# A change to a kernel

A Trainium2 kernel in Tile for eight cores. Each change is traced through the code before it is run; then its result is given, and at the end why.

## The inputs

From the reference program:

~~~python
D_MODEL = 1024
BATCH = 1
SEQ = 512
DEPTH = 1
HEAD_DIM = 128
HEADS_PER_GROUP = 4
DILATED_GROUPS = ((128, 1), (512, 4), (2048, 16))
N_GROUPS = 3
N_ATTN_HEADS = N_GROUPS * HEADS_PER_GROUP
ATTN_QKV_WIDTH = N_ATTN_HEADS * HEAD_DIM
ATTN_OUT_WIDTH = HEADS_PER_GROUP * HEAD_DIM
BAND_BLOCK = 128
LRU_WIDTH = D_MODEL
LRU_HEADS = 4
LRU_HEAD_DIM = LRU_WIDTH // LRU_HEADS
CONV_WIDTH = 4
LRU_C = 8.0
D_FF = 2816
REL_BUCKETS = 32
REL_MAX_DISTANCE = 2048
NORM_EPS = 1e-6
N_BRANCHES = 2
W_IN_COLS = 3 * ATTN_QKV_WIDTH + 2 * LRU_WIDTH + N_BRANCHES * D_MODEL
kernel_name = "hybrid_dilated_attn_rglru_macaron"
_drawn_inputs = setup_float32
def setup_float32(seed: int = 0) -> dict:
    key = jax.random.key(0)
    ks = jax.random.split(key, 32)
    f32 = jnp.float32
    def w(k, shape, fan_in):
        return jax.random.normal(k, shape, f32) * (fan_in ** -0.5)
    def gain(k):
        return 1.0 + 0.05 * jax.random.normal(k, (DEPTH, D_MODEL), f32)
    a0 = jax.random.uniform(ks[20], (DEPTH, LRU_WIDTH), f32, 0.9, 0.999)
    s = a0 ** (1.0 / LRU_C)
    a_param = jnp.log(s) - jnp.log1p(-s)
    return {
        "x": jax.random.normal(ks[0], (BATCH, SEQ, D_MODEL), f32),
        "ffn1_norm_pre": gain(ks[1]),
        "ffn1_norm_post": gain(ks[2]),
        "ffn1_w_gate": w(ks[3], (DEPTH, D_MODEL, D_FF), D_MODEL),
        "ffn1_w_up": w(ks[4], (DEPTH, D_MODEL, D_FF), D_MODEL),
        "ffn1_w_down": w(ks[5], (DEPTH, D_FF, D_MODEL), D_FF),
        "mix_norm_pre": gain(ks[6]),
        "mix_norm_post": gain(ks[7]),
        "w_in": w(ks[8], (DEPTH, D_MODEL, W_IN_COLS), D_MODEL),
        "rel_bias_table": 0.2 * jax.random.normal(ks[9], (REL_BUCKETS, N_ATTN_HEADS), f32),
        "conv_w": w(ks[10], (DEPTH, CONV_WIDTH, LRU_WIDTH), CONV_WIDTH),
        "conv_b": 0.02 * jax.random.normal(ks[11], (DEPTH, LRU_WIDTH), f32),
        "lru_w_x": w(ks[12], (DEPTH, LRU_HEADS, LRU_HEAD_DIM, LRU_HEAD_DIM), LRU_HEAD_DIM),
        "lru_b_x": 0.02 * jax.random.normal(ks[13], (DEPTH, LRU_HEADS, LRU_HEAD_DIM), f32),
        "lru_w_a": w(ks[14], (DEPTH, LRU_HEADS, LRU_HEAD_DIM, LRU_HEAD_DIM), LRU_HEAD_DIM),
        "lru_b_a": 0.02 * jax.random.normal(ks[15], (DEPTH, LRU_HEADS, LRU_HEAD_DIM), f32),
        "lru_a_param": a_param,
        "w_attn_branch": w(ks[16], (DEPTH, ATTN_OUT_WIDTH, D_MODEL), ATTN_OUT_WIDTH),
        "w_rec_branch": w(ks[17], (DEPTH, LRU_WIDTH, D_MODEL), LRU_WIDTH),
        "w_out": w(ks[18], (DEPTH, D_MODEL, D_MODEL), D_MODEL),
        "ffn2_norm_pre": gain(ks[21]),
        "ffn2_norm_post": gain(ks[22]),
        "ffn2_w_gate": w(ks[23], (DEPTH, D_MODEL, D_FF), D_MODEL),
        "ffn2_w_up": w(ks[24], (DEPTH, D_MODEL, D_FF), D_MODEL),
        "ffn2_w_down": w(ks[25], (DEPTH, D_FF, D_MODEL), D_FF),
    }
def setup_float32(seed=0):
    import zlib
    import numpy as np
    out = dict(_drawn_inputs(seed))
    spreads = {}
    factors = {'lru_b_x': 8.0, 'lru_b_a': 8.0, 'ffn2_norm_post': 3.566}
    for name, (base, spread) in spreads.items():
        noise = np.random.default_rng([zlib.crc32(name.encode()), seed]).standard_normal(out[name].shape)
        drawn = base * np.exp(spread * noise) if base else spread * noise
        out[name] = __import__('jax').numpy.asarray(drawn.astype(out[name].dtype))
    for name, factor in factors.items():
        out[name] = (out[name] * factor).astype(out[name].dtype)
    return out
def setup_inputs():
    return {k: jnp.asarray(v).astype(jnp.bfloat16) for k, v in setup_float32(0).items()}
~~~

## The kernel

This version passes the check below. Parts that the changes do not touch are left out, as marked.

~~~python
import math
import numpy as np
import ml_dtypes
import concourse.bass as bass
from concourse import mybir
BF = mybir.dt.bfloat16
F32 = mybir.dt.float32
AF = mybir.ActivationFunctionType
ALU = mybir.AluOpType
AX = mybir.AxisListType
G8 = [list(range(8))]
ALL = ("core_a", "core_b", "hbm")
D = 1024
KT = 8
T = 256
NCH = 2
FF = 352
FT = [(0, 128), (128, 128), (256, 96)]
EPS = 1e-6
MASK = -1.0e30
DEPTH = 3
WARM = 26
FILL = 0.7
L0N = 640
L1N = 384
LN = L0N + 2 * L1N
# ... lines 27 to 45 left out
def _bucket(dist):
    dist = np.asarray(dist)
    nf = np.maximum(dist, 1).astype(np.float64)
    large = 16 + np.floor(np.log(nf / 16) / math.log(2048 / 16) * 16 + 1e-9).astype(np.int64)
    large = np.minimum(large, 31)
    return np.where(dist < 16, dist, large)
def _onehot():
    e = np.zeros((33, LN + 1), np.float32)
    for i in range(L0N + 1):
        d = 385 - i
        e[int(_bucket(d)) if 0 <= d <= 128 else 32, i] = 1.0
    for g, step in ((1, 2), (2, 8)):
        dil = 4 if g == 1 else 16
        for i in range(L1N):
            n = 256 - i
            ok = n >= 0 and n % step == 0 and n // step <= 128
            e[int(_bucket(n // step * dil)) if ok else 32, 1 + L0N + (g - 1) * L1N + i] = 1.0
    return e.astype(ml_dtypes.bfloat16)
def kernel(tc, ins, outs):
    nc = tc.nc
    out = outs[0]
    PE, ACT, DVE, POOL, SP = nc.tensor, nc.scalar, nc.vector, nc.gpsimd, nc.sync
# ... lines 68 to 78 left out
    scratch = nc.dram_tensor("bias_lines", [128, LN], BF)
    pid = SP.partition_id()
    par = SP.snap(pid % 2)
    opp = SP.snap(1 - par)
    hd = SP.snap(pid // 2)
    vpid = DVE.partition_id()
    vpar = DVE.snap(vpid % 2)
    def dram(ap2, offset, dims):
        return bass.AP(ap2, offset, dims)
    from contextlib import ExitStack
    with ExitStack() as es:
        W = es.enter_context(tc.sbuf_pool(name="weights", bufs=1))
        A = es.enter_context(tc.sbuf_pool(name="acts", bufs=1))
        K = es.enter_context(tc.sbuf_pool(name="work", bufs=2))
        PSA = es.enter_context(tc.psum_pool(name="psa", bufs=3))
        PSF = es.enter_context(tc.psum_pool(name="psf", bufs=1))
        PSB = es.enter_context(tc.psum_pool(name="psb", bufs=1))
        PSX = es.enter_context(tc.psum_pool(name="psx", bufs=2))
        def psa(shape, dt=F32, name="psa_t"):
            return PSA.tile(shape, dt, name=name, tag="a")
        def psx(shape, dt=F32, name="psx_t"):
            return PSX.tile(shape, dt, name=name, tag="x")
        x = ins["x"]
        xt = [A.tile([128, D], BF, name=f"xt{i}") for i in range(4)]
        for i in range(2):
            SP.dma_start(out=xt[i][:], in_=x[0, i * 128:(i + 1) * 128, :])
        ident = W.tile([128, 128], BF, name="ident")
        ACT.dma_start(out=ident[:], in_=c_ident[:, :])
        g1b = W.tile([128, KT], BF, name="g1b")
        ACT.dma_start(out=g1b[:], in_=ins["ffn1_norm_pre"][0, :].rearrange("(k p) -> p k", p=128), allow_slow_non_contiguous=True)
        g1T = W.tile([128, KT], F32, name="g1T")
        warm = W.tile([128, 256], BF, name="warm")
        recent = []
        hold = []
        def bulk(dst, src):
            d = SP.dma_start(out=dst, in_=src)
            for m in hold:
                tc.add_manual_dep(d.ins, m.ins.name, mybir.DependencyInfo(mybir.DependencyClass.Sync, mybir.DependencyReason.DATA), reason="leaves the queue to the exchanges")
            hold.clear()
            if len(recent) >= DEPTH:
                tc.add_manual_dep(d.ins, recent[-DEPTH].ins.name, mybir.DependencyInfo(mybir.DependencyClass.Sync, mybir.DependencyReason.DATA), reason="bounded load queue")
            recent.append(d)
        def load_ffn(n):
            wg = W.tile([128, KT, FF], BF, name=f"wg{n}", tag="wg")
            wu = W.tile([128, KT, FF], BF, name=f"wu{n}", tag="wu")
            wd = W.tile([128, 3, D], BF, name=f"wd{n}", tag="wd")
# ... lines 125 to 135 left out
        GN = ("ffn1_norm_post", "mix_norm_pre", "mix_norm_post", "ffn2_norm_pre", "ffn2_norm_post")
        mmat = W.tile([128, 128], F32, name="mmat")
        gin = W.tile([4, 5, 256], BF, name="gin")
        selt = W.tile([4, 128], BF, name="selt")
        lwx = W.tile([128, 2, 128], BF, name="lwx")
        lwa = W.tile([128, 2, 128], BF, name="lwa")
        cw = W.tile([128, 2, 4], BF, name="cw")
        cb = W.tile([128, 2], BF, name="cb")
        lv = W.tile([128, 3], BF, name="lv")
        def small_m():
            POOL.dma_start(out=mmat[:], in_=c_m[:, :])
            POOL.dma_start(out=selt[:], in_=c_sel[:, :])
            for i, n in enumerate(GN):
                POOL.dma_start(out=gin[:, i, :], in_=ins[n][0, :].rearrange("(q c) -> q c", q=4))
        def small_l():
            POOL.dma_start(out=lwx[:], in_=ins["lru_w_x"][0, 0, :, :].rearrange("(o p) f -> p o f", p=128))
            POOL.dma_start(out=lwa[:], in_=ins["lru_w_a"][0, 0, :, :].rearrange("(o p) f -> p o f", p=128))
            for o in range(2):
                POOL.dma_start(out=cw[:, o, :], in_=ins["conv_w"][0, :, o * 128:(o + 1) * 128].rearrange("j p -> p j"), allow_slow_non_contiguous=True)
            POOL.dma_start(out=cb[:], in_=ins["conv_b"][0, :].rearrange("(o p) -> p o", p=128), allow_slow_non_contiguous=True)
            POOL.dma_start(out=lv[:, 0:1], in_=ins["lru_b_x"][0, :, :].rearrange("o p -> p o"), allow_slow_non_contiguous=True)
            POOL.dma_start(out=lv[:, 1:2], in_=ins["lru_b_a"][0, :, :].rearrange("o p -> p o"), allow_slow_non_contiguous=True)
            POOL.dma_start(out=lv[:, 2:3], in_=ins["lru_a_param"][:, :].rearrange("o p -> p o"), allow_slow_non_contiguous=True)
        oh = W.tile([33, LN], BF, name="oh")
        SP.dma_start(out=oh[:, 0:L0N], in_=c_oh[:, bass.ds(opp, L0N)])
        SP.dma_start(out=oh[:, L0N:LN], in_=c_oh[:, L0N + 1:LN + 1])
        tab = W.tile([33, 3], BF, name="tab")
        DVE.memset(tab[:], MASK)
        for g in range(3):
            SP.dma_start(out=tab[0:32, g:g + 1], in_=ins["rel_bias_table"][:, bass.ds(hd + g * 4, 1)], allow_slow_non_contiguous=True)
        xrow = []
        for c in range(NCH):
            t = A.tile([128, 256], BF, name=f"xrow{c}")
            SP.dma_start(out=t[:], in_=x[0, bass.ds(pid * 32 + c * T, 32), :].rearrange("a (q c) -> (a q) c", q=4))
            xrow.append(t)
        w_in = ins["w_in"]
        wq = W.tile([128, KT, 3, 128], BF, name="wq")
        wk = W.tile([128, KT, 3, 128], BF, name="wk")
        wv = W.tile([128, KT, 3, 128], BF, name="wv")
        wl = W.tile([128, KT, 5, 128], BF, name="wl")
        def load_col(dst, off, n=128):
            src = w_in[0, :, bass.ds(off, n)].rearrange("(k p) f -> p k f", p=128)
            for lo in range(0, KT, 4):
                bulk(dst[:, lo:lo + 4], src[:, lo:lo + 4])
        load_col(wl[:, :, 0:2, :].rearrange("p k o f -> p k (o f)"), hd * 256 + 4608, 256)
        for g in range(3):
            load_col(wq[:, :, g, :], hd * 128 + g * 512)
            load_col(wk[:, :, g, :], hd * 128 + (1536 + g * 512))
        for g in range(3):
            load_col(wv[:, :, g, :], hd * 128 + (3072 + g * 512))
        load_col(wl[:, :, 2, :], pid * 128 + 5632)
        load_col(wl[:, :, 3, :], pid * 128 + 6656)
        load_col(wl[:, :, 4, :], pid * 128 + 7680)
        waT = W.tile([128, 4, 128], BF, name="waT")
        wrT = W.tile([128, KT, 128], BF, name="wrT")
        wo = W.tile([128, D], BF, name="wo")
        steps = {}
        def step(name, prio, cost, deps, fn):
            steps[name] = (prio, cost, deps, fn)
        def emit_all():
            done, t = {}, 0.0
            left = dict(steps)
            while left:
                best, soon = None, None
                for n, (prio, cost, deps, fn) in left.items():
                    if any(d not in done for d in deps):
                        continue
                    ready = max([done[d] + lat for d, lat in deps.items()], default=0.0)
                    if ready <= t:
                        if best is None or prio < left[best][0]:
                            best = n
                    elif soon is None or ready < soon:
                        soon = ready
                if best is None:
                    assert soon is not None, list(left)
                    n = int((soon - t) * FILL / 0.13)
                    fill = PSB.tile([128, 1024], F32, name="fill", tag="s") if n else None
# ... lines 213 to 220 left out
        mhalf = W.tile([128, 1], F32, name="mhalf")
        def rstd_of(ms_ap, eps, name, scale=1.0):
            v = K.tile([128, 1], F32, name="v_" + name, tag="rs_v", bufs=4)
            DVE.tensor_scalar(out=v[:], in0=ms_ap, scalar1=scale, scalar2=eps, op0=ALU.mult, op1=ALU.add)
            r = K.tile([128, 1], F32, name="r_" + name, tag="rs_r" + name, bufs=1)
            POOL.tensor_tensor(out=r[:], in0=v[:], in1=mhalf[:], op=ALU.pow)
            return r
        def eng_copy(i, o, a):
            if i % 2 == 0:
                return DVE.tensor_copy(out=o, in_=a)
            return ACT.copy(out=o, in_=a)
        bias = W.tile([128, 896], BF, name="bias")
        dg = W.tile([128, 2, 4, 128], BF, name="dg")
        sm = W.tile([128, 12], F32, name="sm")
        cwf = W.tile([128, 8], F32, name="cwf")
        xrs = A.tile([128, 2, 3 + 512], BF, name="xrs")
        hs = A.tile([128, 512], F32, name="hs")
        kT0 = A.tile([128, 512], BF, name="kT0")
        kT12 = A.tile([128, 2, 256], BF, name="kT12")
        v0 = A.tile([128, 4, 128], BF, name="v0")
        v12 = A.tile([128, 2, 256], BF, name="v12")
        line = K.tile([128, LN], BF, name="line", tag="line", bufs=1)
        def s_warm():
            DVE.memset(warm[:], 0.0)
            POOL.memset(mhalf[:], -0.5)
            pw = psa([128, 512], name="pw")
            for _ in range(WARM):
                PE.matmul(out=pw[:, 0:256], lhsT=warm[:, 0:128], rhs=warm[:], start=True, stop=True)
        def s_gains(i):
            for n in GN[i:i + 1]:
                pgn = psx([128, 256], name="pgn")
                PE.matmul(out=pgn[:], lhsT=selt[:], rhs=gin[:, i, :], start=True, stop=True)
                t = W.tile([128, 256], BF, name="gr_" + n)
                ACT.activation(out=t[:], in_=pgn[:], func=AF.Copy, scale=0.5 if n.startswith("ffn") and n.endswith("post") else 1.0)
                gr[n] = t
        def s_lines(k):
            lo, n, g = ((0, 512, 0), (512, 128, 0), (L0N, L1N, 1), (L0N + L1N, L1N, 2))[k]
            pl = psx([128, 512], name="pl")
            PE.matmul(out=pl[:, 0:n], lhsT=tab[:, g:g + 1].to_broadcast([33, 128]), rhs=oh[:, lo:lo + n], start=True, stop=True)
            ACT.copy(out=line[:, lo:lo + n], in_=pl[:, 0:n])
            if k == 3:
                POOL.dma_start(out=scratch[:, :], in_=line[:])
        def s_bias():
            sc = scratch[:, :]
            POOL.dma_start(out=bias[:, 0:384], in_=bass.AP(sc.tensor, 256, [[LN - 2, 128], [1, 384]]))
            for g in range(2):
                POOL.dma_start(out=bias[:, 384 + g * 256:640 + g * 256], in_=bass.AP(sc.tensor, L0N + g * L1N + 128, [[LN - 1, 128], [1, 256]]))
        def s_taps():
            POOL.tensor_copy(out=cwf[:], in_=cw[:].rearrange("p o j -> p (o j)"))
            for o in range(2):
                for j in range(4):
                    POOL.tensor_scalar(out=dg[:, o, j, :], in0=ident[:], scalar1=cwf[:, o * 4 + j:o * 4 + j + 1], scalar2=None, op0=ALU.mult)
            POOL.memset(xrs[:, :, 0:3], 0.0)
        def s_lruc1():
            DVE.tensor_copy(out=sm[:, 0:2], in_=cb[:])
            DVE.tensor_scalar(out=sm[:, 2:4], in0=lv[:, 0:2], scalar1=0.5, scalar2=None, op0=ALU.mult)
            DVE.tensor_copy(out=sm[:, 6:7], in_=lv[:, 2:3])
            DVE.tensor_scalar(out=sm[:, 7:8], in0=sm[:, 6:7], scalar1=-1.0, scalar2=0.0, op0=ALU.mult, op1=ALU.max)
            ACT.activation(out=sm[:, 8:9], in_=sm[:, 6:7], func=AF.Abs)
            ACT.activation(out=sm[:, 9:10], in_=sm[:, 8:9], func=AF.Exp, scale=-1.0)
            DVE.tensor_scalar(out=sm[:, 10:11], in0=sm[:, 9:10], scalar1=1.0, scalar2=None, op0=ALU.add)
            ACT.activation(out=sm[:, 11:12], in_=sm[:, 10:11], func=AF.Ln)
        def s_lruc2():
            ACT.activation(out=sm[:, 6:7], in_=sm[:, 7:8], func=AF.Tanh)
            DVE.tensor_scalar(out=sm[:, 10:11], in0=sm[:, 10:11], scalar1=-1.0, scalar2=None, op0=ALU.add)
            DVE.tensor_tensor(out=sm[:, 9:10], in0=sm[:, 9:10], in1=sm[:, 10:11], op=ALU.subtract)
            DVE.tensor_tensor(out=sm[:, 9:10], in0=sm[:, 9:10], in1=sm[:, 11:12], op=ALU.add)
            DVE.tensor_tensor(out=sm[:, 9:10], in0=sm[:, 9:10], in1=sm[:, 7:8], op=ALU.add)
            DVE.tensor_scalar(out=sm[:, 4:5], in0=sm[:, 9:10], scalar1=-4.0, scalar2=None, op0=ALU.mult)
            DVE.tensor_scalar(out=sm[:, 5:6], in0=sm[:, 9:10], scalar1=4.0, scalar2=None, op0=ALU.mult)
            DVE.tensor_scalar(out=sm[:, 11:12], in0=sm[:, 9:10], scalar1=-8.0, scalar2=None, op0=ALU.mult)
        class C:
            pass
        cs = []
        for c in range(NCH):
            z = C()
            z.c, z.h = c, xrow[c]
            cs.append(z)
        def open_collective(z, bufs):
            with tc.collective(replica_groups=G8, shared_outs=[b[:] for b in bufs], sems=len(bufs), stream=f"c{z.c}") as cc:
                cc.wait_entry_barrier(synchronizes=[b[:] for b in bufs])
            z.cc, z.sem = cc, dict(zip([id(b) for b in bufs], cc.sems))
        def s_norm0a(z):
            z.u1 = A.tile([128, KT, T], BF, name=f"u1_{z.c}", tag=f"uu{z.c}")
            xs = xt[2 * z.c:2 * z.c + 2]
            ss = [K.tile([128, 1], F32, name="ss0", tag="ss", bufs=4) for t in range(2)]
            junk = [K.tile([128, D], BF, name="junk", tag="junk", bufs=2) for t in range(2)]
            ACT.activation(out=junk[0][:], in_=xs[0][:], func=AF.Square, accum_out=ss[0][:])
            DVE.tensor_tensor_reduce(out=junk[1][:], in0=xs[1][:], in1=xs[1][:], scale=1.0, scalar=0.0, op0=ALU.mult, op1=ALU.add, accum_out=ss[1][:])
            if z.c == 0:
                DVE.tensor_copy(out=g1T[:], in_=g1b[:])
            r = [rstd_of(ss[t][:], EPS, f"x{t}", scale=1.0 / D) for t in range(2)]
            z.xn = []
            for t in range(2):
                xn = K.tile([128, D], BF, name="xn", tag="xn", bufs=2)
                DVE.tensor_scalar(out=xn[:], in0=xs[t][:], scalar1=r[t][:], scalar2=None, op0=ALU.mult)
                z.xn.append(xn)
        def s_norm0b(z, t):
            ut, xn = z.u1, z.xn[t]
            pt = psx([128, KT, 128], BF, name="pt0")
            for k in range(KT):
                PE.transpose(out=pt[:, k, :], in_=xn[:, k * 128:(k + 1) * 128], identity=ident[:])
            DVE.tensor_tensor(out=ut[:, 0:5, t * 128:(t + 1) * 128], in0=pt[:, 0:5, :], in1=g1b[:, 0:5].unsqueeze(2).to_broadcast([128, 5, 128]), op=ALU.mult)
            for k in range(5, KT):
                ACT.activation(out=ut[:, k, t * 128:(t + 1) * 128], in_=pt[:, k, :], func=AF.Copy, scale=g1T[:, k:k + 1])
        def s_up(z, w, rhs, j, part):
            wg, wu, wd = w()
            if j == 0 and part == 0:
                z.ht = K.tile([128, 3, T], BF, name="ht", tag=f"ht{z.c}", bufs=1)
            o, m = FT[j]
            if part == 0:
                z.pg = psa([128, 2, T], name="pg")
            pg = z.pg
            i, ww = part, (wg, wu)[part]
            for k in range(KT):
                PE.matmul(out=pg[0:m, i, :], lhsT=ww[:, k, o:o + m], rhs=rhs(k), start=(k == 0), stop=(k == KT - 1))
            if part == 0:
                return
            th = K.tile([128, T], F32, name="th", tag="th")
            ACT.activation(out=th[0:m, :], in_=pg[0:m, 0, :], func=AF.Tanh, scale=0.5)
            v = K.tile([128, T], F32, name="sv", tag="sv")
            DVE.scalar_tensor_tensor(out=v[0:m, :], in0=th[0:m, :], scalar=1.0, in1=pg[0:m, 0, :], op0=ALU.add, op1=ALU.mult)
            DVE.tensor_tensor(out=z.ht[0:m, j, :].rearrange("p (t s a) -> p s t a", s=8, t=2), in0=v[0:m, :].rearrange("p (s t a) -> p s t a", s=8, t=2),
                              in1=pg[0:m, 1, :].rearrange("p (s t a) -> p s t a", s=8, t=2), op=ALU.mult)
        def send_rows(z, t):
            z.inc += z.cc.remote_dma_broadcast_einops(
                z.recv[t * 64:(t + 1) * 64, :, :], z.part[:, t, :], remote_sem=z.sem[id(z.recv)],
                rearrange="R (S a) (q c) -> S (a q) R c", sizes={"c": 256, "a": 16})
            if t == 1:
                z.cc.wait_inc(z.sem[id(z.recv)], z.inc, acquire=[z.recv[:]])
        def s_down(z, w, t):
            wg, wu, wd = w()
            if t == 0:
                z.part = K.tile([128, 2, D], BF, name="part", tag=f"part{z.c}", bufs=1)
                z.inc = 0
            for n in range(2):
                pd = psa([128, 512], name="pd")
                for j, (o, m) in enumerate(FT):
                    PE.matmul(out=pd[:], lhsT=z.ht[0:m, j, t * 128:(t + 1) * 128], rhs=wd[0:m, j, n * 512:(n + 1) * 512], start=(j == 0), stop=(j == 2))
                eng_copy(n, z.part[:, t, n * 512:(n + 1) * 512], pd[:])
            send_rows(z, t)
        def row_sq(z, src):
            junk = K.tile([128, 256], BF, name="junk2", tag="junk2", bufs=1)
            z.ss = K.tile([128, 1], F32, name="ss1", tag=f"ss{z.c}", bufs=2)
            ACT.activation(out=junk[:], in_=src, func=AF.Square, accum_out=z.ss[:])
        def row_rstd(z, eps):
            pm = psx([128, 1], name="pm")
            PE.matmul(out=pm[:], lhsT=mmat[:], rhs=z.ss[:], start=True, stop=True)
            return rstd_of(pm[:], eps, f"n{z.c}")
        def s_fold(z):
            z.pf = PSF.tile([128, 256], F32, name="pf", tag="pf")
            for r in range(8):
                PE.matmul(out=z.pf[:], lhsT=ident[:], rhs=z.recv[:, r, :], start=(r == 0), stop=(r == 7))
            row_sq(z, z.pf[:])
        def s_post(z, gpost, last):
            z.r1 = row_rstd(z, 4 * EPS)
        def s_post2(z, gpost, last):
            r1 = z.r1
            tmp = K.tile([128, 256], F32, name="ptmp", tag="ptmp", bufs=1)
            DVE.scalar_tensor_tensor(out=tmp[:], in0=z.pf[:], scalar=r1[:], in1=gr[gpost][:], op0=ALU.mult, op1=ALU.mult)
            if last:
                z.ob = K.tile([128, 256], BF, name="ob", tag=f"ob{z.c}", bufs=1)
# ... lines 383 to 387 left out
            h = A.tile([128, 256], F32, name="h", tag=f"h{z.c}", bufs=2)
# ... lines 389 to 391 left out
        def s_pre(z, gpre):
            z.r2 = row_rstd(z, EPS)
        def s_pre2(z, gpre):
            r2 = z.r2
            z.urow = K.tile([128, 256], BF, name="urow", tag=f"urow{z.c}", bufs=1)
            DVE.scalar_tensor_tensor(out=z.urow[:], in0=z.h[:], scalar=r2[:], in1=gr[gpre][:], op0=ALU.mult, op1=ALU.mult)
        def s_gather(z):
            pt = psx([128, 2, 128], BF, name="ptu")
            own = K.tile([128, 4, 2, 32], BF, name="uown", tag=f"uown{z.c}", bufs=1)
            for c2 in range(2):
                PE.transpose(out=pt[:, c2, :], in_=z.urow[:, c2 * 128:(c2 + 1) * 128], identity=ident[:])
            for c2 in range(2):
                z.marker = eng_copy(c2, own[:, :, c2, :].rearrange("p q t -> p t q"), pt[:, c2, :].rearrange("p (t q) -> p t q", q=4))
            inc = z.cc.remote_dma_broadcast_einops(
                z.ug[:].rearrange("p r k t -> p r (k t)"), own[:].rearrange("p q c t -> p (q c t)"),
                remote_sem=z.sem[id(z.ug)], repeat="R p f -> S p R f")
            z.cc.wait_inc(z.sem[id(z.ug)], inc, acquire=[z.ug[:]])
        def new_recv(z):
            z.recv = K.tile([128, 8, 256], BF, name="recv", tag=f"recv{z.c}", bufs=1)
        def s_open1(z):
            new_recv(z)
            z.ug = A.tile([128, 8, KT, 32], BF, name="ugm", tag=f"um{z.c}")
            open_collective(z, [z.recv, z.ug])
        def s_open2(z):
            new_recv(z)
            z.ugm = z.ug
            z.ug = A.tile([128, 8, KT, 32], BF, name="ugf", tag=f"uu{z.c}")
            z.mga = A.tile([128, 8, 128], BF, name="mga", tag=f"ma{z.c}")
            z.mgr = A.tile([128, 8, 256], BF, name="mgr", tag=f"mo{z.c}")
            open_collective(z, [z.mga, z.mgr, z.recv, z.ug])
        def s_open3(z):
            z.uf2 = z.ug
            new_recv(z)
            z.og = A.tile([128, 8, 256], BF, name="og", tag=f"mo{z.c}")
            open_collective(z, [z.recv, z.og])
        def proj(o, lhs, u):
            for k in range(KT):
                PE.matmul(out=o, lhsT=lhs(k), rhs=u(k), start=(k == 0), stop=(k == KT - 1))
        def s_xr(z, o):
            c, ug = z.c, z.ug
            if o == 0:
                z.up = K.tile([128, KT, 128], BF, name="up", tag=f"up{c}", bufs=1)
                z.uf = K.tile([128, KT, T], BF, name="uf", tag=f"uf{c}", bufs=1)
                DVE.tensor_copy(out=z.up[:].rearrange("p k (r t) -> p k r t", r=8), in_=ug[:, :, :, bass.ds(vpar, 16, step=2)].rearrange("p r k t -> p k r t"))
                z.px = psa([128, 2, T], name="pxr")
            px = z.px
            proj(px[:, o, :], lambda k: wl[:, k, o, :], lambda k: ug[:, :, k, :])
            if o == 0:
                return
            ACT.copy(out=xrs[:, :, 3 + c * T:3 + (c + 1) * T], in_=px[:])
        def s_uf(z):
            for r0 in range(2):
                DVE.tensor_copy(out=z.uf[:, 4 * r0:4 * r0 + 4, :].rearrange("p k (r t) -> p k r t", r=8), in_=z.ug[:, :, 4 * r0:4 * r0 + 4, :].rearrange("p r k t -> p k r t"))
        def s_conv(z):
            c = z.c
            pc = psa([128, 2, T], name="pc")
            z.xc = K.tile([128, 2, T], BF, name="xc", tag=f"xc{c}", bufs=1)
            for o in range(2):
                for j in range(4):
                    PE.matmul(out=pc[:, o, :], lhsT=dg[:, o, j, :], rhs=xrs[:, o, c * T + j:c * T + j + T], start=(j == 0), stop=(j == 3))
            for o in range(2):
                ACT.activation(out=z.xc[:, o, :], in_=pc[:, o, :], func=AF.Identity, bias=sm[:, o:o + 1])
        def s_lru(z):
            c, xc = z.c, z.xc
            pg = psa([128, 2, T], name="pgt")
            for i, ww in ((0, lwa), (1, lwx)):
                for o in range(2):
                    PE.matmul(out=pg[:, i, :], lhsT=ww[:, o, :], rhs=xc[:, o, :], start=(o == 0), stop=(o == 1))
            t_ = [K.tile([128, T], F32, name=n, tag=n, bufs=1) for n in ("ta", "tx", "av", "a2", "tl", "m1", "zz")]
            ta, tx, a, a2, tl, m1, zz = t_
            ACT.activation(out=ta[:], in_=pg[:, 0, :], func=AF.Tanh, scale=0.5, bias=sm[:, 3:4])
            ACT.activation(out=a2[:], in_=ta[:], func=AF.Exp, scale=sm[:, 11:12], bias=sm[:, 11:12])
            ACT.activation(out=tl[:], in_=ta[:], func=AF.Tanh, scale=sm[:, 5:6], bias=sm[:, 5:6])
            ACT.activation(out=tx[:], in_=pg[:, 1, :], func=AF.Tanh, scale=0.5, bias=sm[:, 2:3])
            ACT.activation(out=a[:], in_=ta[:], func=AF.Exp, scale=sm[:, 4:5], bias=sm[:, 4:5])
            ri = K.tile([128, T], mybir.dt.int32, name="ri", tag="ri", bufs=1)
            z.scan = (a, a2, tl, tx, m1, zz, ri)
        def s_lru2(z):
            a, a2, tl, tx, m1, zz, ri = z.scan
            DVE.scalar_tensor_tensor(out=zz[:], in0=a2[:], scalar=1.0, in1=tl[:], op0=ALU.add, op1=ALU.mult)
            DVE.tensor_scalar(out=ri[:], in0=zz[:].bitcast(mybir.dt.int32), scalar1=-0.5, scalar2=float(0x5f3759df), op0=ALU.mult, op1=ALU.add)
            rq = ri[:].bitcast(F32)
            DVE.tensor_tensor(out=tl[:], in0=rq, in1=zz[:], op=ALU.mult)
            DVE.scalar_tensor_tensor(out=tl[:], in0=tl[:], scalar=-0.5, in1=rq, op0=ALU.mult, op1=ALU.mult)
            DVE.scalar_tensor_tensor(out=rq, in0=tl[:], scalar=1.5, in1=rq, op0=ALU.add, op1=ALU.mult)
        def s_lru3(z):
            a, a2, tl, tx, m1, zz, ri = z.scan
            DVE.scalar_tensor_tensor(out=m1[:], in0=tx[:], scalar=1.0, in1=z.xc[:, bass.ds(vpar, 1), :].rearrange("p o t -> p (o t)"), op0=ALU.add, op1=ALU.mult)
            rq = ri[:].bitcast(F32)
            DVE.tensor_tensor(out=tl[:], in0=rq, in1=zz[:], op=ALU.mult)
            DVE.scalar_tensor_tensor(out=a2[:], in0=tl[:], scalar=-0.5, in1=rq, op0=ALU.mult, op1=ALU.mult)
            DVE.scalar_tensor_tensor(out=zz[:], in0=a2[:], scalar=1.5, in1=tl[:], op0=ALU.add, op1=ALU.mult)
        def s_scan(z):
            c = z.c
            a, a2, tl, tx, m1, zz, ri = z.scan
            DVE.scalar_tensor_tensor(out=m1[:], in0=zz[:], scalar=0.5, in1=m1[:], op0=ALU.mult, op1=ALU.mult)
            DVE.tensor_tensor_scan(out=hs[:, c * T:(c + 1) * T], data0=a[:], data1=m1[:],
                                   initial=(0.0 if c == 0 else hs[:, c * T - 1:c * T]), op0=ALU.mult, op1=ALU.add)
        def s_yr(z):
            c, ug = z.c, z.ug
            py = psa([128, 2, T], name="py")
            proj(py[:, 0, :], lambda k: wl[:, k, 2, :], lambda k: ug[:, :, k, :])
            y2 = K.tile([128, T], F32, name="y2", tag="y2", bufs=1)
            ACT.activation(out=y2[:], in_=py[:, 0, :], func=AF.Square)
            z.y2, z.py = y2, py
        def s_y2(z):
            y2, py = z.y2, z.py
            DVE.scalar_tensor_tensor(out=y2[:], in0=y2[:], scalar=1.0 / 0.044715, in1=py[:, 0, :], op0=ALU.add, op1=ALU.mult)
        def s_y3(z):
            y2 = z.y2
            z.ty = K.tile([128, T], F32, name="ty", tag=f"ty{c}", bufs=1)
            ACT.activation(out=z.ty[:], in_=y2[:], func=AF.Tanh, scale=0.044715 * math.sqrt(2.0 / math.pi))
        def s_y4(z):
            py = z.py
            DVE.scalar_tensor_tensor(out=z.ty[:], in0=z.ty[:], scalar=1.0, in1=py[:, 0, :], op0=ALU.add, op1=ALU.mult)
        def s_gl(z, i):
            ug = z.ug
            if i == 0:
                z.pgl = psa([128, 2, T], name="pgl")
                z.tg = K.tile([128, 2, T], F32, name="tg", tag=f"tg{z.c}", bufs=1)
            proj(z.pgl[:, i, :], lambda k: wl[:, k, 3 + i, :], lambda k: ug[:, :, k, :])
            if i == 1:
                ACT.activation(out=z.tg[:], in_=z.pgl[:], func=AF.Tanh, scale=0.5)
        def s_q(z):
            z.qT = K.tile([128, 3, 128], BF, name="qT", tag=f"qT{z.c}", bufs=1)
            pq = psa([128, 3, 128], name="pq")
            for g in range(3):
                proj(pq[:, g, :], lambda k: wq[:, k, g, :], lambda k: z.up[:, k, :])
            ACT.activation(out=z.qT[:], in_=pq[:], func=AF.Copy, scale=1.0 / math.sqrt(128.0))
        def s_k(z, h):
            c, ug = z.c, z.ug
            if h == 1:
                proj(z.pk[:, 256:512], lambda k: wk[:, k, 0, :], lambda k: ug[:, :, k, :])
                DVE.tensor_copy(out=kT12[:, :, c * 128:(c + 1) * 128], in_=z.pk[:, 0:256].rearrange("p (g n) -> p g n", g=2))
                ACT.copy(out=kT0[:, c * T:(c + 1) * T], in_=z.pk[:, 256:512])
                return
            z.pk = pk = psa([128, 512], name="pk")
            for g in range(2):
                proj(pk[:, g * 128:(g + 1) * 128], lambda k: wk[:, k, g + 1, :], lambda k: z.up[:, k, :])
        def s_v(z, h):
            c = z.c
            if h == 0:
                z.pv = psa([128, 512], name="pv")
                proj(z.pv[:, 0:256], lambda k: z.up[:, k, :], lambda k: wv[:, k, 1:3, :])
                return
            pv = z.pv
            for t in range(2):
                proj(pv[:, 256 + t * 128:384 + t * 128], lambda k: z.uf[:, k, t * 128:(t + 1) * 128], lambda k: wv[:, k, 0, :])
            ACT.copy(out=v12[:, c, :], in_=pv[:, 0:256])
            ACT.copy(out=v0[:, 2 * c:2 * c + 2, :], in_=pv[:, 256:512].rearrange("p (t n) -> p t n", t=2))
        def geometry(c):
            n0, n1 = (256, 128) if c == 0 else (384, 256)
            return n0, n1, (0 if c == 0 else 128), n0 + 2 * n1
        def s_score(z):
            n0, n1, k0, tot = geometry(z.c)
            ps = PSB.tile([128, 1024], F32, name="ps", tag="s")
# ... lines 548 to 557 left out
            mx = K.tile([128, 1], F32, name="mx", tag="mx")
            DVE.tensor_reduce(out=mx[:], in_=ps[:, 0:tot], axis=AX.X, op=ALU.max, negate=True)
            z.ps, z.mx = ps, mx
        def s_exp(z):
            ps, mx, tot = z.ps, z.mx, geometry(z.c)[3]
            z.pr = K.tile([128, 896], BF, name="pr", tag=f"pr{z.c}", bufs=1)
            den = K.tile([128, 1], F32, name="den", tag="den")
            ACT.activation(out=z.pr[:, 0:tot], in_=ps[:, 0:tot], func=AF.Exp, bias=mx[:], accum_out=den[:])
            z.den = den
        def s_prob(z):
            den, tot = z.den, geometry(z.c)[3]
            rd = K.tile([128, 1], F32, name="rd", tag="rd")
            DVE.reciprocal(out=rd[:], in_=den[:])
            DVE.tensor_scalar(out=z.pr[:, 0:tot], in0=z.pr[:, 0:tot], scalar1=rd[:], scalar2=None, op0=ALU.mult)
        def s_ptrans(z):
            nb = geometry(z.c)[3] // 128
            pt = psx([128, 8, 128], BF, name="ptp")
            for b in range(nb):
                PE.transpose(out=pt[:, b, :], in_=z.pr[:, b * 128:(b + 1) * 128], identity=ident[:])
            z.prT = K.tile([128, 7, 128], BF, name="prT", tag=f"prT{z.c}", bufs=1)
            hb = nb // 2
            DVE.tensor_copy(out=z.prT[:, 0:hb, :], in_=pt[:, 0:hb, :])
            ACT.copy(out=z.prT[:, hb:nb, :], in_=pt[:, hb:nb, :])
        def s_pv(z):
            n0, n1, k0, tot = geometry(z.c)
            vals = [v0[:, (k0 // 128) + i, :] for i in range(n0 // 128)]
            for g in range(2):
                vals += [v12[:, i, g * 128:(g + 1) * 128] for i in range(n1 // 128)]
            po = psx([128, 128], name="po")
            for b, v in enumerate(vals):
                PE.matmul(out=po[:], lhsT=v, rhs=z.prT[:, b, :], start=(b == 0), stop=(b == len(vals) - 1))
            oa = K.tile([128, 128], BF, name="oa", tag=f"oa{z.c}", bufs=1)
            DVE.tensor_copy(out=oa[:], in_=po[:])
            send_all(z, z.mga, oa)
        def send_all(z, dst, src):
            inc = z.cc.remote_dma_broadcast_einops(dst[:], src[:], remote_sem=z.sem[id(dst)], repeat="R p f -> S p R f")
            z.cc.wait_inc(z.sem[id(dst)], inc, acquire=[dst[:]])
        def s_rec(z):
            rc = K.tile([128, T], BF, name="rc", tag=f"rc{z.c}", bufs=1)
            DVE.scalar_tensor_tensor(out=rc[:], in0=hs[:, z.c * T:(z.c + 1) * T], scalar=0.5, in1=z.ty[:], op0=ALU.mult, op1=ALU.mult)
            send_all(z, z.mgr, rc)
        def s_merge_r(z):
            z.pm = psa([128, 512], name="pmr")
            for r in range(8):
                PE.matmul(out=z.pm[:, 0:T], lhsT=wrT[:, r, :], rhs=z.mgr[:, r, :], start=(r == 0), stop=(r == 7))
            z.m2 = K.tile([128, T], F32, name="m2", tag=f"m2{z.c}", bufs=1)
            DVE.scalar_tensor_tensor(out=z.m2[:], in0=z.tg[:, 1, :], scalar=1.0, in1=z.pm[:, 0:T], op0=ALU.add, op1=ALU.mult)
        def s_merge_a(z):
            mga, tg = z.mga, z.tg
            pm = psx([128, T], name="pma")
            for h in range(4):
                PE.matmul(out=pm[:], lhsT=waT[:, h, :], rhs=mga[:, 2 * h:2 * h + 2, :].rearrange("p r i -> p i r"), start=(h == 0), stop=(h == 3))
            m0 = K.tile([128, T], F32, name="m0", tag="m0", bufs=1)
            DVE.scalar_tensor_tensor(out=m0[:], in0=tg[:, 0, :], scalar=1.0, in1=pm[:], op0=ALU.add, op1=ALU.mult)
            z.mt = K.tile([128, T], BF, name="mt", tag=f"mt{z.c}", bufs=1)
            DVE.tensor_tensor(out=z.mt[:].rearrange("p (t s a) -> p s t a", s=8, t=2), in0=m0[:].rearrange("p (s t a) -> p s t a", s=8, t=2),
                              in1=z.m2[:].rearrange("p (s t a) -> p s t a", s=8, t=2), op=ALU.add)
        def s_wout(z):
            z.part = K.tile([128, 2, D], BF, name="part", tag=f"part{z.c}", bufs=1)
            z.inc = 0
            for t in range(2):
                for n in range(2):
                    pd = psa([128, 512], name="pdo")
                    PE.matmul(out=pd[:], lhsT=z.mt[:, t * 128:(t + 1) * 128], rhs=wo[:, n * 512:(n + 1) * 512], start=True, stop=True)
                    eng_copy(n, z.part[:, t, n * 512:(n + 1) * 512], pd[:])
                send_rows(z, t)
        step("warm", 0, 0.213 * WARM, {}, s_warm)
        step("small_l", 2, 0.0, {"small_m": 0.0}, small_l)
        step("small_m", 1, 0.0, {"norm0a_1": 0.0}, small_m)
        for i in range(5):
            step(f"gains{i}", 5, 0.15, {"up1_2_0" if i < 2 else "gather1_0": 0.0, **({f"gains{i - 1}": 0.4} if i else {})}, lambda i=i: s_gains(i))
        step("gains", 0, 0.0, {"gains4": 0.0}, lambda: None)
        step("taps", 3, 0.0, {"small_l": 0.0}, s_taps)
        step("lruc1", 3, 0.0, {"gather1_0": 0.0}, s_lruc1)
        step("lruc", 3, 0.0, {"lruc1": 0.5}, s_lruc2)
        for k in range(4):
            step(f"line{k}", 6, 0.25, {f"line{k - 1}": 0.6} if k else {"gains1": 0.5}, lambda k=k: s_lines(k))
        step("bias", 1, 0.0, {"line3": 6.0, "gather1_0": 0.0}, s_bias)
        def load_mid():
            hold.append(cs[0].marker)
            bulk(waT[:], ins["w_attn_branch"][0, :, :].rearrange("(k p) f -> p k f", p=128))
            bulk(wrT[:], ins["w_rec_branch"][0, :, :].rearrange("(k p) f -> p k f", p=128))
            bulk(wo[:], ins["w_out"][0, :, :])
        ffn2 = []
        step("load2", 0, 0.0, {"down1_1_1": 0.0, "load_mid": 0.0}, lambda: ffn2.append(load_ffn(2)))
        step("load_mid", 0, 0.0, {"gather1_0": 0.0}, load_mid)
        for z in cs:
            c = z.c
            def add(name, prio, cost, deps, fn, *a, z=z, c=c):
                step(f"{name}_{c}", prio + (c if prio < 100 else 40 * c), cost, {(d[1:] if d[0] == "@" else f"{d}_{c}"): l for d, l in deps.items()}, lambda: fn(z, *a))
            o = 1 - c
            add("open1", 0.5, 0.0, {"@warm": 0.0} if c == 0 else {"@norm0a_0": 0.0}, s_open1)
            add("norm0a", 0, 0.0, {"@warm": 0.0} if c == 0 else {"@norm0_1_0": 0.0}, s_norm0a)
            for t in range(2):
                add(f"norm0_{t}", 0, 0.7, {"norm0a": 0.0 if c == 0 else 1.8, **({"@ug1_2_0": 0.0} if c else {}), **({"norm0_0": 0.0} if t else {})}, s_norm0b, t)
            for f, w, base in ((1, lambda: ffn1, 200), (2, lambda: ffn2[0], 600)):
                rhs = (lambda k, z=z: z.u1[:, k, :]) if f == 1 else (lambda k, z=z: z.uf2[:, :, k, :])
                for j in range(3):
                    d = ({"norm0_1": 1.6 + 0.4 * c} if f == 1 else {"gather2": 3.3, "open3": 0.0, "@load2": 0.0}) if j == 0 else {f"up{f}_{j - 1}": 0.0}
                    add(f"ug{f}_{j}", base + j, 1.05, d, s_up, w, rhs, j, 0)
                    add(f"up{f}_{j}", base + j, 1.05, {f"ug{f}_{j}": 0.0}, s_up, w, rhs, j, 1)
                add(f"down{f}_0", base + 3, 1.6, {f"up{f}_2": 1.5, **({"open1": 0} if f == 1 else {})}, s_down, w, 0)
                add(f"down{f}_1", base + 4, 1.6, {f"down{f}_0": 0.0}, s_down, w, 1)
            for n, src, gp, gn in ((1, "down1_1", "ffn1_norm_post", "mix_norm_pre"), (2, "wout", "mix_norm_post", "ffn2_norm_pre"), (3, "down2_1", "ffn2_norm_post", None)):
                turn = {f"@post{n}_0": 0.0} if c == 1 else ({f"@post{n - 1}_1": 0.0} if n > 1 else {})
                add(f"fold{n}", 10, 1.05, {src: {1: 2.8, 2: 2.4, 3: 2.6}[n], **turn}, s_fold)
                add(f"post{n}", 11, 0.1, {f"fold{n}": 0.8, ("@gains1" if n == 1 else "@gains"): 0.4}, s_post, gp, n == 3)
                add(f"postb{n}", 11, 0.0, {f"post{n}": 0.8}, s_post2, gp, n == 3)
                if n < 3:
                    add(f"pre{n}", 12, 0.1, {f"postb{n}": 1.5}, s_pre, gn)
                    add(f"preb{n}", 12, 0.0, {f"pre{n}": 0.8}, s_pre2, gn)
                    add(f"gather{n}", 13, 0.2, {f"preb{n}": 0.6}, s_gather)
                    add(f"open{n + 1}", 14, 0.0, {f"gather{n}": 3.0} if n == 2 else {"gl": 0.0}, (s_open2, s_open3)[n - 1])
            add("xr0", 300, 1.05, {"gather1": 3.3}, s_xr, 0)
            add("xr", 300, 1.05, {"xr0": 0.0}, s_xr, 1)
            add("conv", 20, 1.05, {"xr": 0.7, "@lruc": 3.0}, s_conv)
            add("q", 301, 1.6, {"xr": 0.0}, s_q)
            add("lru", 21, 0.55, {"conv": 0.7, **({"@scan_0": 0.0} if c else {})}, s_lru)
            for a_, b_, l_, f_ in (("lru2", "lru", 1.9, s_lru2), ("lru3", "lru2", 2.0, s_lru3), ("scan", "lru3", 1.5, s_scan)):
                add(a_, 27, 0.0, {b_: l_}, f_)
            add("uf", 300, 0.0, {"q": 0.0}, s_uf)
            add("k12", 302, 1.05, {"q": 0.0}, s_k, 0)
            add("k", 302, 1.05, {"k12": 0.0}, s_k, 1)
            add("v12", 303, 1.05, {"k": 0.0}, s_v, 0)
            add("v", 303, 1.05, {"v12": 0.0, "uf": 0.0}, s_v, 1)
            add("score", 22, 0.6, {"k": 0.8, "@bias": 4.0, **({"@score_0": 0.0, "@v_0": 0.0} if c else {})}, s_score)
            add("yr", 304, 1.05, {"v": 0.0}, s_yr)
            add("gl0", 305, 1.05, {"yr": 0.0}, s_gl, 0)
            add("gl", 305, 1.05, {"gl0": 0.0}, s_gl, 1)
            add("exp", 22, 0.0, {"score": 0.8 + 0.4 * c}, s_exp)
            add("prob", 22, 0.0, {"exp": 0.8 + 0.3 * c}, s_prob)
            add("y2", 22, 0.0, {"yr": 0.5}, s_y2)
            add("y3", 22, 0.0, {"y2": 0.5}, s_y3)
            add("y4", 22, 0.0, {"y3": 0.5}, s_y4)
            add("ptrans", 23, 0.6, {"prob": 0.4}, s_ptrans)
            add("pv", 24, 0.5, {"ptrans": 0.8, "v": 0.8, "open2": 0.0}, s_pv)
            add("rec", 23, 0.0, {"scan": 0.0, "y4": 0.0, "open2": 0.0}, s_rec)
            add("merge_r", 25, 1.05, {"rec": 5.0}, s_merge_r)
            add("merge", 25, 0.55, {"pv": 3.4, "merge_r": 0.0}, s_merge_a)
            add("wout", 26, 1.5, {"merge": 1.1}, s_wout)
        E = mybir.EngineType
        with tc.manual_schedule(engines={E.PE, E.Activation, E.DVE, E.Pool}):
            emit_all()
~~~

## The check

Each version is built for the chip and then run in the instruction-level simulator with its race detector on. The run must end, and the outputs must be finite and agree with the reference within bounds. A version can fail by a data race, a semaphore race, a deadlock, NaN or inf, wrong values, a read of memory that it has not written, or a refusal by the build. The simulator fills memory that was never written with NaN and refuses most reads of bytes that still belong to an earlier tile. Tile gives a tile its slot at its first write; tiles of one tag take their slots in the order in which the code first writes them, while other ready work may be reordered; a deadlock over slots is found when the kernel is built.

## Change 1, to the kernel above

~~~diff
--- before.py
+++ after.py
@@ -183,9 +183,6 @@
             load_col(wk[:, :, g, :], hd * 128 + (1536 + g * 512))
         for g in range(3):
             load_col(wv[:, :, g, :], hd * 128 + (3072 + g * 512))
-        load_col(wl[:, :, 2, :], pid * 128 + 5632)
-        load_col(wl[:, :, 3, :], pid * 128 + 6656)
-        load_col(wl[:, :, 4, :], pid * 128 + 7680)
         waT = W.tile([128, 4, 128], BF, name="waT")
         wrT = W.tile([128, KT, 128], BF, name="wrT")
         wo = W.tile([128, D], BF, name="wo")
@@ -294,7 +291,7 @@
         cs = []
         for c in range(NCH):
             z = C()
-            z.c, z.h = c, xrow[c]
+            z.c, z.h, z.pgs = c, xrow[c], {}
             cs.append(z)
         def open_collective(z, bufs):
             with tc.collective(replica_groups=G8, shared_outs=[b[:] for b in bufs], sems=len(bufs), stream=f"c{z.c}") as cc:
@@ -336,8 +333,13 @@
                 PE.matmul(out=pg[0:m, i, :], lhsT=ww[:, k, o:o + m], rhs=rhs(k), start=(k == 0), stop=(k == KT - 1))
             if part == 0:
                 return
-            th = K.tile([128, T], F32, name="th", tag="th")
+            z.pgs[j] = pg
+        def s_upt(z, j):
+            pg, m = z.pgs[j], FT[j][1]
+            z.th = th = K.tile([128, T], F32, name="th", tag="th")
             ACT.activation(out=th[0:m, :], in_=pg[0:m, 0, :], func=AF.Tanh, scale=0.5)
+        def s_upv(z, j):
+            pg, th, m = z.pgs[j], z.th, FT[j][1]
             v = K.tile([128, T], F32, name="sv", tag="sv")
             DVE.scalar_tensor_tensor(out=v[0:m, :], in0=th[0:m, :], scalar=1.0, in1=pg[0:m, 0, :], op0=ALU.add, op1=ALU.mult)
             DVE.tensor_tensor(out=z.ht[0:m, j, :].rearrange("p (t s a) -> p s t a", s=8, t=2), in0=v[0:m, :].rearrange("p (s t a) -> p s t a", s=8, t=2),
@@ -635,6 +637,9 @@
         step("bias", 1, 0.0, {"line3": 6.0, "gather1_0": 0.0}, s_bias)
         def load_mid():
             hold.append(cs[0].marker)
+            load_col(wl[:, :, 2, :], pid * 128 + 5632)
+            load_col(wl[:, :, 3, :], pid * 128 + 6656)
+            load_col(wl[:, :, 4, :], pid * 128 + 7680)
             bulk(waT[:], ins["w_attn_branch"][0, :, :].rearrange("(k p) f -> p k f", p=128))
             bulk(wrT[:], ins["w_rec_branch"][0, :, :].rearrange("(k p) f -> p k f", p=128))
             bulk(wo[:], ins["w_out"][0, :, :])
@@ -656,7 +661,9 @@
                     d = ({"norm0_1": 1.6 + 0.4 * c} if f == 1 else {"gather2": 3.3, "open3": 0.0, "@load2": 0.0}) if j == 0 else {f"up{f}_{j - 1}": 0.0}
                     add(f"ug{f}_{j}", base + j, 1.05, d, s_up, w, rhs, j, 0)
                     add(f"up{f}_{j}", base + j, 1.05, {f"ug{f}_{j}": 0.0}, s_up, w, rhs, j, 1)
-                add(f"down{f}_0", base + 3, 1.6, {f"up{f}_2": 1.5, **({"open1": 0} if f == 1 else {})}, s_down, w, 0)
+                    add(f"upt{f}_{j}", 1, 0.0, {f"up{f}_{j}": 0.1}, s_upt, j)
+                    add(f"upv{f}_{j}", 1, 0.0, {f"upt{f}_{j}": 0.4}, s_upv, j)
+                add(f"down{f}_0", base + 3, 1.6, {f"upv{f}_2": 0.9, **({"open1": 0} if f == 1 else {})}, s_down, w, 0)
                 add(f"down{f}_1", base + 4, 1.6, {f"down{f}_0": 0.0}, s_down, w, 1)
             for n, src, gp, gn in ((1, "down1_1", "ffn1_norm_post", "mix_norm_pre"), (2, "wout", "mix_norm_post", "ffn2_norm_pre"), (3, "down2_1", "ffn2_norm_post", None)):
                 turn = {f"@post{n}_0": 0.0} if c == 1 else ({f"@post{n - 1}_1": 0.0} if n > 1 else {})
@@ -667,7 +674,7 @@
                     add(f"pre{n}", 12, 0.1, {f"postb{n}": 1.5}, s_pre, gn)
                     add(f"preb{n}", 12, 0.0, {f"pre{n}": 0.8}, s_pre2, gn)
                     add(f"gather{n}", 13, 0.2, {f"preb{n}": 0.6}, s_gather)
-                    add(f"open{n + 1}", 14, 0.0, {f"gather{n}": 3.0} if n == 2 else {"gl": 0.0}, (s_open2, s_open3)[n - 1])
+                    add(f"open{n + 1}", 14, 0.0, {f"gather{n}": 3.0} if n == 2 else {"q": 0.0}, (s_open2, s_open3)[n - 1])
             add("xr0", 300, 1.05, {"gather1": 3.3}, s_xr, 0)
             add("xr", 300, 1.05, {"xr0": 0.0}, s_xr, 1)
             add("conv", 20, 1.05, {"xr": 0.7, "@lruc": 3.0}, s_conv)
@@ -682,8 +689,8 @@
             add("v", 303, 1.05, {"v12": 0.0, "uf": 0.0}, s_v, 1)
             add("score", 22, 0.6, {"k": 0.8, "@bias": 4.0, **({"@score_0": 0.0, "@v_0": 0.0} if c else {})}, s_score)
             add("yr", 304, 1.05, {"v": 0.0}, s_yr)
-            add("gl0", 305, 1.05, {"yr": 0.0}, s_gl, 0)
-            add("gl", 305, 1.05, {"gl0": 0.0}, s_gl, 1)
+            add("gl0", 305 if c == 0 else 330, 1.05, ({"yr": 0.0} if c == 0 else {"pv": 0.0}), s_gl, 0)
+            add("gl", 305 if c == 0 else 330, 1.05, {"gl0": 0.0, **({"pv": 0.0} if c else {})}, s_gl, 1)
             add("exp", 22, 0.0, {"score": 0.8 + 0.4 * c}, s_exp)
             add("prob", 22, 0.0, {"exp": 0.8 + 0.3 * c}, s_prob)
             add("y2", 22, 0.0, {"yr": 0.5}, s_y2)
@@ -692,8 +699,8 @@
             add("ptrans", 23, 0.6, {"prob": 0.4}, s_ptrans)
             add("pv", 24, 0.5, {"ptrans": 0.8, "v": 0.8, "open2": 0.0}, s_pv)
             add("rec", 23, 0.0, {"scan": 0.0, "y4": 0.0, "open2": 0.0}, s_rec)
-            add("merge_r", 25, 1.05, {"rec": 5.0}, s_merge_r)
-            add("merge", 25, 0.55, {"pv": 3.4, "merge_r": 0.0}, s_merge_a)
+            add("merge_r", 25, 1.05, {"rec": 3.6, "gl": 0.5}, s_merge_r)
+            add("merge", 25, 0.55, {"pv": 3.4, "merge_r": 0.0, "gl": 0.0}, s_merge_a)
             add("wout", 26, 1.5, {"merge": 1.1}, s_wout)
         E = mybir.EngineType
         with tc.manual_schedule(engines={E.PE, E.Activation, E.DVE, E.Pool}):
~~~

### Trace

1. The diff, hunk by hunk.
 - Three `load_col` calls for `wl[:, :, 2..4, :]` leave the early load list.
 - `z.pgs = {}` is added to each chunk object.
 - `s_up` now stops at `z.pgs[j] = pg`. `s_upt` does the Tanh into `z.th` (tag `th`, bufs 2), and `s_upv` does the two DVE operations into `z.ht`.
 - `load_mid` gains the three `load_col` calls, ahead of `waT`, `wrT` and `wo`.
 - Steps `upt{f}_{j}` and `upv{f}_{j}` are added at priority 1, and `down{f}_0` waits for `upv{f}_2`.
 - `open2` depends on `q` in place of `gl`. It touches `z.ug`, `z.cc`, `z.sem`, tags `uu`, `ma`, `mo` and `recv`.
 - For chunk 1, `gl0` and `gl` move behind `pv` at priority 330.
 - `merge_r` takes `rec: 3.6` and `gl: 0.5`; `merge` also takes `gl`.

2. The moved loads. Is `wl[:, :, 2]` written before `proj(py[:, 0, :], lambda k: wl[:, k, 2, :], ...)`? `load_mid` depends on `gather1_0` at priority 0, while `yr_0` lies behind `xr0_0` (`"gather1": 3.3`), `q`, `k` and `v`. The DMA is therefore traced first, and Tile adds the read-after-write wait. `cs[0].marker` is set inside `s_gather`, so it exists. Each column makes two `bulk` calls, `lo` = 0 and 4, into the same slices as before. The first call takes the `hold` entry and the others keep the `recent[-DEPTH]` bound of 3. This closes.

3. PSUM slots for `pg`. Tag `a` has 3 slots, and each `pg` is 2 * 256 * 4 = 2048 bytes, one bank. Can a fourth tile of the tag be first written on the PE before the first one's last reader has been emitted? For the first chunk, taking the printed costs and latencies:
 - `ug1_0` writes pg0, then `up1_0` ends at t.
 - `ug1_1` writes pg1 and ends at t + 1.05. `upt1_0` became ready at t + 0.1, so it is emitted here.
 - `up1_1` ends at t + 2.10. `upv1_0` became ready at t + 1.45 and is emitted here, the last reader of pg0.
 - `ug1_2` writes pg2, `upt1_1` follows, then `upv1_1` and `up1_2`.
 About two unread `pg` tiles are live at once, which fits 3 slots along this printed ordering. The body of `emit_all` is partly left out, so its exact time update is not seen.

4. `z.th` is one name per chunk. Could `upt1_1` overwrite it before `upv1_0` reads it? `upt1_1` needs `up1_1` to end plus 0.1, which is t + 2.20, and `upv1_0` is picked at t + 2.10. For the last trip, `upt1_2` needs `up1_2` plus 0.1, and `upv1_1` was ready 0.4 after `upt1_1`, before `up1_2` ended. The name holds the right tile each time.

5. Operands of the split. `s_upv` reads `th` (SBUF) and `pg[0:m, 0, :]` (PSUM), then `v` (SBUF) and `pg[0:m, 1, :]`. That is one PSUM tensor each, within the limit the Trainium skill gives under "PSUM — Partial Sum Buffer". `ht` is whole before `s_down`, because `down{f}_0` waits for `upv{f}_2`, and the previous step puts j = 0 and 1 ahead of it.

6. The new `open2` dependency. The old line had `{"gl": 0.0}`; the new one has `{"q": 0.0}`. What does `s_open2` change? It runs `z.ugm = z.ug` and then `z.ug = A.tile([128, 8, KT, 32], BF, name="ugf", tag=f"uu{z.c}")`. From that call on, the name `z.ug` means the buffer for the second gather, not the one `gather1` filled.

7. Which steps read `z.ug` after `q`? Each fetches it when its function runs:
 - `s_uf`: `in_=z.ug[:, 4 * r0:4 * r0 + 4, :]...`
 - `s_k` with h = 1: `c, ug = z.c, z.ug`, then `proj(z.pk[:, 256:512], ..., lambda k: ug[:, :, k, :])`
 - `s_yr`: `c, ug = z.c, z.ug`
 - `s_gl`: `ug = z.ug`
 None of them is changed to `z.ugm`. In the passing version `open2` followed `gl`, and `gl` follows `yr`, `v`, `uf` and `k`, so all four had run. That protection went with the dependency.

8. Does `open2_0` really run before them? When `q_0` is done, `open2_0` is ready at latency 0 with priority 14. `uf_0` has 300 and `k12_0` has 302, and `k_0` waits for `k12_0`. The printed selection is `if best is None or prio < left[best][0]`, so 14 precedes 300 and 302. Chunk 1 has `open2_1` at 15 against `uf_1` at 340. The swap precedes every one of the four readers, in both chunks. Question 7 thus leads to a failure.

9. What is in `ugf` at that time? Its data writes come from `s_gather` for `gather2`, whose `remote_dma_broadcast_einops` targets `z.ug[:]`, with `wait_inc(..., acquire=[z.ug[:]])`. `gather2` lies behind `preb2`, `fold2`, `wout`, `merge` and `pv`, and `pv` needs `k`, `v` and `uf`. So no peer can have sent the second gather when `s_uf` or `s_k` reads. The only earlier touch of `ugf` is `open_collective`, which lists it in `shared_outs` and in the entry barrier and writes no data. Tag `uu0` has one slot (pool `acts`, bufs 1), last filled as `z.u1`, the normalised input of the first FFN. The first such reads are the DVE copies of `s_uf` and the moving operand of the PE in `s_k`: 8 * 8 * 32 * 2 = 4096 bytes per partition that belong to `u1`, or that were never written as `ugf`.

10. Could this surface under another letter first? If the bytes were let through, `k`, `v`, `yr` and `gl` would be computed from the wrong activations, giving wrong values. The check, however, refuses most reads of bytes that still belong to an earlier tile, which comes before any output. A slot deadlock in the build is possible in principle; the printed lines do not show one, since the opening of the collective already claims the tile, after the last reads of `u1`. A race with peers' later sends is less likely first, because those sends depend on this core's `pv` result.

11. The remaining places. `gl_1` behind `pv_1` writes `z.tg` before `merge_r_1`, which waits for `gl`; the order is right, but `s_gl` also reads the swapped `z.ug`. `mgr` takes tag `mo` and `mga` tag `ma`, which have no earlier user in the printed lines. `recv` is re-made after `fold1`, which has consumed the old one, since `gather1` follows `fold1`. `z.sem` and `z.cc` are replaced after `gather1` has used them.

12. Weighing. The split of the up projection and the moved loads hold on the printed lines. The early `open2` rebinds `z.ug` in front of `s_uf`, `s_k`, `s_yr` and `s_gl` in both chunks, on every core and schedule. The forecast is a read of a gather buffer that nothing has yet filled, met at the first `uf` or `k` reads of chunk 0, with a build deadlock over that tile and wrong values as less likely forms.

Verdict before the run: it reads memory that it has not written, or goes out of bounds (chance of passing: 4 in 100).

### Result

The version read memory that it had not written, or went out of bounds.

~~~text
concourse.bass_interp.WorkerFailure: Worker process crashed during simulation: 1 (exit code 1), 2 (exit code 1), 3 (exit code 1), 4 (exit code 1), 5 (exit code 1), 6 (exit code 1)
Worker 1 raised RuntimeError: Attempt to read data for sbuf tensor ugf_771 (id: 124) accessed memory that's potentially conflicting with
- u1_0_232 (line 301, id: 48)
~~~

## Trying a fix

Steps 6 to 9 found it: worker 1's refused read names `ugf_771` (id 124), still holding bytes of `u1_0_232` (line 301, id 48), chunk 0's tag `uu0`. The four late readers need the first gather's buffer under a name that `s_open2` does not rebind.

~~~diff
--- before.py
+++ after.py
@@ -413,9 +413,8 @@
         def s_open1(z):
             new_recv(z)
-            z.ug = A.tile([128, 8, KT, 32], BF, name="ugm", tag=f"um{z.c}")
+            z.ug = z.ugm = A.tile([128, 8, KT, 32], BF, name="ugm", tag=f"um{z.c}")
             open_collective(z, [z.recv, z.ug])
         def s_open2(z):
             new_recv(z)
-            z.ugm = z.ug
             z.ug = A.tile([128, 8, KT, 32], BF, name="ugf", tag=f"uu{z.c}")
             z.mga = A.tile([128, 8, 128], BF, name="mga", tag=f"ma{z.c}")
@@ -444,5 +443,5 @@
         def s_uf(z):
             for r0 in range(2):
-                DVE.tensor_copy(out=z.uf[:, 4 * r0:4 * r0 + 4, :].rearrange("p k (r t) -> p k r t", r=8), in_=z.ug[:, :, 4 * r0:4 * r0 + 4, :].rearrange("p r k t -> p k r t"))
+                DVE.tensor_copy(out=z.uf[:, 4 * r0:4 * r0 + 4, :].rearrange("p k (r t) -> p k r t", r=8), in_=z.ugm[:, :, 4 * r0:4 * r0 + 4, :].rearrange("p r k t -> p k r t"))
         def s_conv(z):
             c = z.c
@@ -491,5 +490,5 @@
                                    initial=(0.0 if c == 0 else hs[:, c * T - 1:c * T]), op0=ALU.mult, op1=ALU.add)
         def s_yr(z):
-            c, ug = z.c, z.ug
+            c, ug = z.c, z.ugm
             py = psa([128, 2, T], name="py")
             proj(py[:, 0, :], lambda k: wl[:, k, 2, :], lambda k: ug[:, :, k, :])
@@ -508,5 +507,5 @@
             DVE.scalar_tensor_tensor(out=z.ty[:], in0=z.ty[:], scalar=1.0, in1=py[:, 0, :], op0=ALU.add, op1=ALU.mult)
         def s_gl(z, i):
-            ug = z.ug
+            ug = z.ugm
             if i == 0:
                 z.pgl = psa([128, 2, T], name="pgl")
@@ -522,5 +521,5 @@
             ACT.activation(out=z.qT[:], in_=pq[:], func=AF.Copy, scale=1.0 / math.sqrt(128.0))
         def s_k(z, h):
-            c, ug = z.c, z.ug
+            c, ug = z.c, z.ugm
             if h == 1:
                 proj(z.pk[:, 256:512], lambda k: wk[:, k, 0, :], lambda k: ug[:, :, k, :])
~~~

`ugm` has tag `um` to itself, with one slot per chunk and no later tile, so its gathered data stays readable after the early `open2`. `s_gather` and `s_open3` still take `ugf` through `z.ug`. No SBUF is added. The remaining risk is a second fault that the first hid, such as one from the earlier entry barrier. The printed dependencies show none, so a pass is likelier. Chance of passing: 80 in 100.

The patched version passed the check.

The pass confirms that the four late readers work from `ugm`, and that the risk named in the forecast, the earlier entry barrier, did not fail the check; the patched version was not run on a chip. It cures the fault, adds no ordering, and keeps the early `open2`, the split and the moved loads. Setting `z.ugm` already in `s_open1` was not tested alone. No other printed reader needs mending.

## Why change 1 failed

The deciding rule, from the stated check, is that the simulator refuses most reads of bytes that still belong to an earlier tile, and it refused this one. The `acquire=` of the second gather's wait holds this core's later reads and writes of the buffer, not those placed before it, so it could not hold the four readers. Before the change, `open2` followed `gl`, so all four had fetched `z.ug` before the rebinding.

A chip would be harmed (not run): by the code, group 0's keys and values (`kT0`, `v0`), `py` of `s_yr` and the two gates of `s_gl` would come from stale bytes instead of the gathered activations.

The trace in hindsight. The forecast was right. Steps 6 to 9 decided it and hold: the rebinding, the four late readers, priority 14 against 300 and 302, and `uu` last held by `u1`. Recounted: 8 * 8 * 32 * 2 = 4096 bytes; 2 * 256 * 4 = 2048.

Step 3 rested on the left-out part of `emit_all`, as it said; the patched version keeps the split and passed, so those slots did not fail the check. Step 10's doubt, a slot deadlock in the build, is settled: the failing version reached the simulator, which refused the read. Step 9's alternative, never-written bytes, is settled in favour of `u1`. The message names the tensor, not the instruction, so which of the readers was refused first stays open.

To carry over. When a step that rebinds a shared attribute is moved earlier, list every function that fetches that attribute at call time, and check that each one meant for the old buffer still runs before the rebinding or takes the buffer under a name that the step does not rebind.
